# A change to a kernel

A Trainium2 kernel in raw Bass. Each change is traced through the code before it is run; then its result is given, and at the end why.

## The inputs

From the reference program:

~~~python
D_MODEL = 1024
BATCH = 1
SEQ = 256
DEPTH = 2
GRID_W = 64
NA_HEADS = 8
NA_HEAD_DIM = 64
NA_WIDTH = NA_HEADS * NA_HEAD_DIM
NA_ROWS = 8
NA_COLS = 16
Q_BLOCK_COLS = 16
KEY_BAND_COLS = Q_BLOCK_COLS + NA_COLS
N_COL_BLOCKS = GRID_W // Q_BLOCK_COLS
F_GROUPS = 4
F_GROUP_DIM = 128
F_WIDTH = F_GROUPS * F_GROUP_DIM
IN_COLS = 3 * NA_WIDTH + F_WIDTH + 2 * D_MODEL
D_FF = 2816
RMS_EPS = 1e-6
HEAD_DIM = 64
ROT_DIM = HEAD_DIM // 4
ROPE_THETA = 500000.0
NORM_EPS = 1e-6
Q_BLOCK = 128
SB_HEADS = 4
NSA_HEADS = 8
NSA_GROUPS = 2
NSA_HPG = NSA_HEADS // NSA_GROUPS
NSA_CMP_LEN = 32
NSA_CMP_STRIDE = 16
NSA_CMP_HIDDEN = 2 * HEAD_DIM
NSA_SEL_LEN = 64
NSA_SEL_N = 16
NSA_WINDOW = 512
NSA_FORCED_SCORE = 1.0e4
DSA_HEADS = 4
DSA_IDX_HEADS = 8
DSA_IDX_DIM = 32
DSA_IDX_ROT = DSA_IDX_DIM // 4
DSA_TOPK = 256
SB_W = SB_HEADS * HEAD_DIM
NSA_QW = NSA_HEADS * HEAD_DIM
NSA_KVW = NSA_GROUPS * HEAD_DIM
DSA_QW = DSA_HEADS * HEAD_DIM
D_IN = sum(IN_WIDTHS)
def setup_inputs(seed=0):
    out = dict(first_inputs(seed))
    for name, value in second_inputs(seed + 1).items():
        if name != "x":
            out[name + "_2"] = value
    return out
def setup_inputs(seed=0):
    import zlib
    import numpy as np
    out = dict(_drawn_inputs(seed))
    spreads = {}
    factors = {'ffn1_norm_2': 3.031,
     'nsa_q_norm_2': 8.0,
     'nsa_k_norm_2': 8.0,
     'dsa_q_norm_2': 8.0,
     'dsa_k_norm_2': 8.0,
     'ffn2_norm_2': 4.496}
    for name, (base, spread) in spreads.items():
        noise = np.random.default_rng([zlib.crc32(name.encode()), seed]).standard_normal(out[name].shape)
        drawn = base * np.exp(spread * noise) if base else spread * noise
        out[name] = jnp.asarray(drawn.astype(out[name].dtype))
    for name, factor in factors.items():
        out[name] = (out[name] * factor).astype(out[name].dtype)
    return out
~~~

## The kernel

This version passes the check below. Parts that the changes do not touch are left out, as marked.

~~~python
from contextlib import ExitStack
import numpy as np
from concourse import mybir
F32 = mybir.dt.float32
F32R = mybir.dt.float32r
ACT = mybir.ActivationFunctionType
ALU = mybir.AluOpType
AX = mybir.AxisListType
P = 128
D = 1024
KD = D // P
T = 256
# ... lines 13 to 36 left out
class Stream:
# ... lines 38 to 117 left out
    def chunk(self, pe, base, slot, c):
        part = c // 2
        if c != 1:
            pe.wait_ge(self.split[part], base + slot + 3)
        return self.parts(slot, c)
# ... lines 123 to 151 left out
def masked_scores(nc, out, neg_max, scores, bias, scale):
    return nc.vector.tensor_tensor_reduce(out, scores, bias, scale, 3.0e38, ALU.add, ALU.min,
                                          neg_max)
class Marks:
    def __init__(self, sem, prefix, totals, before=None):
# ... lines 157 to 162 left out
    def inc(self, instruction, name):
        self.made[name] += 1
        instruction.then_inc(self.sem[name], 1)
    def need(self, eng, layer, name, k):
        eng.wait_ge(self.sem[name], self.first[name] + layer * self.totals[name] + k)
# ... lines 168 to 207 left out
    s.py = [ps(f"ps_y{i}", [P, HALF], F32) for i in range(4)]
# ... lines 209 to 269 left out
def joint_gains(s):
# ... lines 271 to 277 left out
    nc.vector.tensor_scalar(s.joint_weights[:, :, 1], s.joint_weights[:, :, 1], EPS, None, ALU.add)
# ... lines 279 to 329 left out
def residual(s, w, n, j, came):
# ... lines 331 to 337 left out
    s.nc.vector.scalar_tensor_tensor(xs, y_region(s, c0, c1), factor, xs, ALU.mult,
                                     ALU.add).then_inc(s.x_ready, 1)
def enter(s, w, n, came):
    nc, dve = s.nc, s.nc.vector
    g = s.gains[n]
    def add(j):
# ... lines 344 to 351 left out
    add(0)
    add(1)
    low(0)
    add(2)
    low(1)
    add(3)
    low(2)
    low(3)
    add(4)
# ... lines 361 to 390 left out
def add_squares(s, n):
    nc, dve = s.nc, s.nc.vector
    for p in range(1, KD // 2):
# ... lines 394 to 396 left out
        nc.vector.tensor_tensor(s.squares[:, 0], s.squares[:, 0], s.squares[:, p],
                                ALU.add).then_inc(s.sums_ready, 2 if n == 0 and p == 3 else 1)
# ... lines 399 to 401 left out
    nc.vector.tensor_tensor(s.squares[:, 0, 0:T], s.squares[:, 0, 0:T], s.squares[:, 0, T:2 * T],
                            ALU.add).then_inc(s.sums_ready, 1)
# ... lines 404 to 485 left out
    gate, bank = w.parts(slot, 0), s.pj[slot % 2]
# ... lines 487 to 504 left out
def ffn_first(s, w, base, slot0, n):
    pe = s.nc.tensor
    gate0, up0 = w.chunk(pe, base, slot0, 0), w.chunk(pe, base, slot0, 1)
# ... lines 508 to 612 left out
def ffn_down(s, w, base, slot, h_count, stop=False):
    nc, pe = s.nc, s.nc.tensor
    hi, lo = w.chunk(pe, base, slot, 2)
# ... lines 616 to 684 left out
def ffn_vector(s, w, base, slot0, n, f, came):
    nc, dve = s.nc, s.nc.vector
    c0 = f * FC
    def add_gate(before, k):
        w.wait_taken(dve, base + before, slot0 + k, 0)
        p = k % 2
        nc.vector.tensor_reduce(s.act[:, p], s.pj[p][:].rearrange("p (j t) -> p t j", j=2), AX.X,
                                ALU.add).then_inc(s.gate_added, 1)
# ... lines 693 to 702 left out
    def add_up(before, k):
        w.wait_taken(dve, base + before, slot0 + k, 1)
        p = k % 2
        nc.vector.tensor_reduce(s.hid[:, p], s.pa[p][:].rearrange("p (j t) -> p t j", j=2), AX.X,
                                ALU.add).then_inc(s.up_added, 1)
# ... lines 708 to 787 left out
def normed_vector(s, mark, g, n, between=None):
# ... lines 789 to 811 left out
def normed_scalar(s, mark, layer, p0=0, p1=KD // 2):
# ... lines 813 to 819 left out
MIX1_TOTALS = dict(
# ... lines 821 to 824 left out
    summed=8, m_hi=8, m_ready=8, xn_raw=4, xn_hi=4, xn_ready=4)
# ... lines 826 to 842 left out
    m.gate = s.over
# ... lines 844 to 875 left out
def wide_part(s, w, base, slot0, q0, j, banks, xh, xl, n=None):
    q = q0 + j
    hi, lo = w.chunk(s.nc.tensor, base, slot0 + q // 3, q % 3)
# ... lines 879 to 894 left out
def project_out(s, merged_hi, merged_lo, w, base, slot0, q0, mark, layer):
    pe = s.nc.tensor
    for k in O_ORDER:
        q = q0 + k
        hi, lo = w.chunk(pe, base, slot0 + q // 3, q % 3)
# ... lines 900 to 912 left out
def mix1_tensor(s, m, mark, w, base, slot0, n, layer):
    nc, pe = s.nc, s.nc.tensor
    def need(name, k):
        mark.need(pe, layer, name, k)
# ... lines 917 to 960 left out
    def gate(idx):
        if idx >= 2:
            need("gate_ready", idx - 1)
        project(s, w, base, slot0, Q_GATE + idx, s.pj[idx % 2][:, 0:T])
# ... lines 965 to 991 left out
    def branch(c, j):
        q = Q_Y + c
        hi, lo = w.chunk(pe, base, slot0 + q // 3, q % 3)
# ... lines 995 to 1031 left out
def mix1_scalar(s, m, mark, w, base, slot0, n, layer):
    nc, act = s.nc, s.nc.scalar
    def need(name, k):
        mark.need(act, layer, name, k)
# ... lines 1036 to 1065 left out
    def gate(idx):
        q = Q_GATE + idx
        w.wait_taken(act, base, slot0 + q // 3, q % 3)
        mark.inc(nc.scalar.copy(m.gate[:, idx // 2, idx % 2], s.pj[idx % 2][:, 0:T]), "gate_ready")
# ... lines 1070 to 1087 left out
    for job in range(4):
# ... lines 1089 to 1104 left out
    for job in range(4, 8):
# ... lines 1106 to 1124 left out
    for c in range(KD):
        need("summed", c + 1)
# ... lines 1127 to 1134 left out
def mix1_vector(s, m, mark, w, base, slot0, n, layer):
    nc, dve = s.nc, s.nc.vector
    def need(name, k):
        mark.need(dve, layer, name, k)
# ... lines 1139 to 1201 left out
            mark.inc(nc.vector.tensor_tensor(m.ol[:, pair], out, m.oh[:, pair].bitcast(F32),
                                             ALU.subtract), "o_ready")
    for two in range(PAIRS // 2):
        job = 4 * two
        masked(job)
        masked(job + 1)
        masked(job + 2)
        probs(job)
        masked(job + 3)
        probs(job + 1)
        probs(job + 2)
        probs(job + 3)
        if two == 0:
            split(6)
            split(7)
            split(8)
        else:
            outs(0)
            split(9)
            split(10)
            low(1, 11)
            outs(1)
    def gated(c):
        q, b = Q_Y + c, c % 2
        need("sigmoid_ready", 2 * c + 2)
        w.wait_taken(dve, base, slot0 + q // 3, q % 3)
        mark.inc(nc.vector.tensor_tensor(m.gy[:, b].rearrange("p j t -> p (j t)"),
                                         m.gate[:, c].rearrange("p j t -> p (j t)"),
                                         s.pj[b][:], ALU.mult), "gated")
    def summed(c):
        need("gated", c + 1)
        mark.inc(nc.vector.tensor_tensor(m.m[:, c % 2], m.gy[:, c % 2, 0], m.gy[:, c % 2, 1],
                                         ALU.add), "summed")
    def merged_low(c):
        need("m_hi", c + 1)
        mark.inc(nc.vector.tensor_tensor(s.nl[:, c], m.m[:, c % 2], s.nh[:, c].bitcast(F32),
                                         ALU.subtract), "m_ready")
    for c in range(KD):
        gated(c)
        if c >= 1:
            merged_low(c - 1)
        summed(c)
        for part, slot in MERGE1_LOWS.get(c, ()):
            low(part, slot)
    low(0, 15)
    merged_low(KD - 1)
    low(1, 14)
    low(1, 15)
    low(0, 16)
def move_on(eng, sem, count, by):
    eng.wait_ge(sem, count)
    eng.sem_inc(sem, by)
GATES = 3 * KD
P2_SBQ, P2_WIDE, P2_CMP, P2_REST, P2_G0, P2_Y = 0, 4, 20, 24, 26, 50
P2_GATE = list(range(P2_G0, P2_Y))
P2_O = P2_Y + KD
UNSPLIT = ((1, 6), (0, 7), (1, 7))
UNSPLIT_AFTER = {(1, 5): 2, (0, 6): 1}
REST_SLOT = P2_REST // 3
NG = NSA_HEADS + DSA_HEADS + 2 * NSA_GROUPS + 1
NORM_W = NG * DH
ZN_DV, ZN_NVW = NORM_W, NORM_W + DH
ZN_W = ZN_NVW + NSA_GROUPS * DH
ZI_IK, ZI_IW, ZI_GATE, ZI_NVS, ZI_DK = 256, 288, 296, 320, 448
NQ_W, ROT = NSA_HEADS * DH, DH // 4
KD_AT = (NSA_HEADS + DSA_HEADS) * DH
NKV = 2 * NSA_GROUPS + 1
SBW = T + P
REPLACED = -3.0e38
NSA_JOBS = [(p, i, br) for p in range(NSA_HEADS // 2) for i in range(TT) for br in (1, 2)]
DSA_JOBS = [(p, i, 3) for i in range(TT) for p in range(DSA_HEADS // 2)]
JOBS = NSA_JOBS + DSA_JOBS
QUADS = len(JOBS) // 4
LOOP_GATE = GATES - len(JOBS)
def score_bank(s, job, e):
    r, width = job % 4, (JOBS[job][1] + 1) * P
    pair = (s.py[3], s.pa[1]) if r < 2 else (s.py[0], s.py[1])
    return pair[e][:, r % 2 * width:(r % 2 + 1) * width]
def quad_out(s, job):
    p, i, br = JOBS[job]
# ... lines 1282 to 1291 stand in the diff
    sk_ready=2, wide_ready=10, z_done=4, zm_ready=4, abs_ready=4, e_ready=4,
    l_ready=4, sp_ready=4, sp_hi=4, sp_lo=4, d_done=4, dm_ready=4, w_ready=4, osb_done=2, osb_hi=2, osb_ready=2,
    xg_done=1, xb_ready=1, gate_ready=24, hid_ready=2,
    part_ready=1, sum_done=1, silu_exp=1, cmp2_done=1, kc_raw=1, square_ready=4, ms_ready=2, root_ready=2, vec_step=64,
    iq_turned=1, iqd_ready=1, k_turned=1, q_turned=1, k_ready=1, kc_dup=1, iqT_done=1, ikT_done=1,
    iqT_ready=1, ikT_ready=1, qT_done=3, qT_ready=3, kT_done=3, kT_ready=3, kcT_done=1,
    kcT_ready=1, vbd_ready=1, gate_exp=1, gate_sig=1, idx_done=2, relu_ready=8, acc_ready=16,
    dbias_ready=2, cs_done=1, cs_ready=1, cexp_ready=1, cp_ready=1, pcT_done=1, pcT_ready=1,
    scores_done=20, biased=20, exp_ready=40, inv_sum=20,
    probs_ready=20, probsT_done=20, probsT_ready=20, pv_done=QUADS, o_hi=6, o_ready=6,
    sigmoid_ready=KD + 1, most_done=8, gated=8, last_gated=8, summed=16, m_hi=8, m_ready=8, xn_raw=4,
    xn_hi=4, xn_ready=4)
PAR2 = NORM_W + DH + 2 * DH + 2 * (CMP_LEN // 2)
def mix2_state(sb, s):
    zn = sb("m2_z_heads", [P, TT, ZN_W], F32)
    over = s.over[:].rearrange("p k j t -> p (k j t)")
    tmp = over[:, 0:TT * NORM_W]
    zv = sb("m2_z_sbv_cmp", [P, TT, HALF], F32)
    sq = sb("m2_sb_qT", [P, 2, T], F32)
    sk = sb("m2_sb_kT", [P, 2, T], F32)
    sw = sb("m2_weights", [P, 2, HALF], F32)
    sc = sb("m2_scores", [P, 2, HALF], F32)
    oh = sb("m2_attn_hi", [P, 8, T], F32R)
    ol = sb("m2_attn_lo", [P, 8, T], F32R)
    m = State()
    m.par = sb("m2_params", [P, PAR2], F32)
    m.sq = sq
    m.sk = sk
    m.zv = zv
    m.sc = sc
    m.sw = sw
    m.oh = oh
    m.ol = ol
    m.zi = sb("m2_z_index_v", [P, TT, ZI_DK], F32)
    m.zn = zn
    m.xb = over[:, 9 * T:9 * T + CH].rearrange("p (a o g c) -> p a o g c", a=2, o=16, g=2)
    m.squares = tmp[:, :].rearrange("p (i n) -> p i n", i=TT)
    rows = s.squares[:].rearrange("p i d -> p (i d)")
    m.ikdup = rows[:, 3 * T:4 * T].rearrange("p (i e d) -> p i e d", i=TT, e=4)
    m.vbd = s.hid[:].rearrange("p a (h d) -> p (a h) d", d=DH)
    few = sb("m2_probsT_few", [P, 2, 2, P], F32)
    m.pT = [few[:, 0], few[:, 1], s.over_h[:, 0], s.over_h[:, 1]]
    m.qT = sb("m2_qT", [P, 6, T], F32)
    m.kT = sb("m2_kT", [P, NKV, T], F32)
    m.iqT = sq
    m.pcT = sk[:, 0]
    m.ikT = rows[:, 4 * T:5 * T]
    m.relu = [sc[:, 0], sc[:, 1]] + [over[:, (8 + 2 * u) * T:(10 + 2 * u) * T] for u in range(4)]
    m.kcbd = sb("m2_kc_block", [P, NSA_GROUPS, 2, CB], F32)
    m.gate = ([s.squares[:].rearrange("p i d -> p (i d)")[:, g * T:] for g in range(8)]
             + [s.over[:].rearrange("p k j t -> p (k j t)")[:, g * T:] for g in range(16)])
    m.part = s.act[:, 0]
    m.sig = s.act[:, 1, 0:2 * NSA_GROUPS * CB]
    m.fold = sb("m2_fold", [P, 2 * CB], F32)
    m.hidk = sb("m2_hidden_k", [P, NSA_GROUPS * CB], F32)
    m.hidv = sb("m2_hidden_v", [P, NSA_GROUPS, 4, CB], F32)
    m.kc = sb("m2_kc", [2 * CB, DH], F32)
    m.kcs = sb("m2_kc_square", [2 * CB, DH], F32)
    m.kc2 = sb("m2_kc_twice", [2 * CB, 2, DH], F32)
    m.stat = sb("m2_stats", [P, 4, TT * NG], F32)
    m.kstat = sb("m2_kc_stats", [2 * CB, 4], F32)
    m.turn = [m.qT[:, j] for j in range(4)]
    m.turn_kc = [s.act[0:2 * CB, 1, j * DH:(j + 1) * DH] for j in range(4)]
    m.acc = sw[:, 0].rearrange("p (i t) -> p i t", i=TT)
    m.work = sw[:, 1].rearrange("p (i t) -> p i t", i=TT)
    m.scs = (sc[:, 0], sc[:, 1], zv[:, 0], zv[:, 1])
    m.dbias = s.act
    m.m8 = sb("m2_top8", [P, 8], F32)
    m.iws = sb("m2_index_w", [P, TT, IDX_HEADS], F32)
    m.gsig = sb("m2_branch_gates", [P, TT, 3 * NSA_HEADS], F32)
    m.cs = sk[:, 1].rearrange("p (i h c) -> p i h c", i=TT, c=CB)
    m.cmx = sb("m2_cmp_max", [P, 2, TT * NSA_HEADS], F32)
    m.nmax = sb("m2_neg_max", [P, 4, 2], F32)
    m.sum = sb("m2_exp_sum", [P, 4, 2], F32)
    m.inv = sb("m2_inv_exp_sum", [P, 4, 2], F32)
    m.gy = zv[:, :].rearrange("p a (b t) -> p a b t", b=2)
    m.gz = sw[:, :].rearrange("p a (b t) -> p a b t", b=2)
    m.m = [zn[:, c // 4, c % 4 * T:(c % 4 + 1) * T] for c in range(KD)]
    m.causal = sb("m2_causal", [P, TT, T], F32)
    m.sbmask = sb("m2_sb_mask", [P, SBW], F32)
# ... lines 1372 to 1381 left out
def mix2_tensor(s, m, mark, w, base, slot0, n, layer):
    nc, pe = s.nc, s.nc.tensor
    def need(name, k):
        mark.need(pe, layer, name, k)
    def gate(g, between=None):
        if g < 2:
            need("dm_ready", 3 + g)
        else:
            need("gate_ready", g - 1)
        if g == 0:
            need("ikT_ready", 1)
        project(s, w, base, slot0, P2_GATE[g], s.pj[g % 2][:, 0:T], between=between)
# ... lines 1394 to 1430 left out
    q0, q1 = w.chunk(pe, base, slot0, 0), w.chunk(pe, base, slot0, 1)
# ... lines 1432 to 1445 left out
    k0 = w.chunk(pe, base, slot0, 2)
# ... lines 1447 to 1618 left out
        for job in jobs:
# ... lines 1620 to 1623 left out
        for job in jobs:
# ... lines 1625 to 1638 left out
        for job in range(4 * quad, 4 * quad + 4):
# ... lines 1640 to 1647 left out
    def branch(c, ks):
        q = P2_Y + c
        hi, lo = w.chunk(pe, base, slot0 + q // 3, q % 3)
# ... lines 1651 to 1662 left out
    for quad in range(QUADS):
# ... lines 1664 to 1666 left out
        gate(LOOP_GATE + 4 * quad)
        gate(LOOP_GATE + 4 * quad + 1)
        turn(4 * quad)
        turn(4 * quad + 1)
        gate(LOOP_GATE + 4 * quad + 2)
        turn(4 * quad + 2)
        gate(LOOP_GATE + 4 * quad + 3)
# ... lines 1674 to 1683 left out
    for c in range(2, KD):
        need("gated", c - 1)
        branch(c, range(6))
        need("last_gated", c - 1)
        branch(c, (6, 7))
    project_out(s, s.nh, s.nl, w, base, slot0, P2_O, mark, layer)
def mix2_scalar(s, m, mark, w, base, slot0, n, layer):
    nc, act = s.nc, s.nc.scalar
    fed = [6]
    def need(name, k):
        mark.need(act, layer, name, k)
    def chunk(q, wait=True):
        while fed[0] <= q:
            part, slot = (1, fed[0] // 3 + 1) if fed[0] % 3 == 0 else (0, fed[0] // 3 + 2)
            if fed[0] % 3 == 2 and slot == REST_SLOT:
                w.early_hi(act, base, slot0 + slot)
            elif fed[0] % 3 != 1 and (part, slot) not in UNSPLIT:
                w.round_hi(act, part, base, slot0 + slot, 1 + UNSPLIT_AFTER.get((part, slot), 0),
                           1 if (part, slot) == (0, REST_SLOT + 1) else 2)
            fed[0] += 1
        if wait:
            w.wait_taken(act, base, slot0 + q // 3, q % 3)
    def gate_out(g):
        q = P2_GATE[g]
        w.wait_taken(act, base, slot0 + q // 3, q % 3)
        mark.inc(nc.scalar.copy(m.gate[g][:, 0:T], s.pj[g % 2][:, 0:T]), "gate_ready")
    def gate(g):
        chunk(P2_GATE[g], False)
        gate_out(g)
    def wide(b, dests):
        if b < 4:
            chunk(P2_WIDE + 4 * b + 3)
# ... lines 1716 to 1752 left out
    wide(0, [m.zv[:, i] for i in range(TT)])
    chunk(P2_WIDE + 4, False)
    sb_softplus(0)
    wide(1, [m.zi[:, i] for i in range(TT)])
    chunk(P2_WIDE + 8, False)
    sb_weights(0)
    need("wide_ready", 4)
    mark.inc(nc.scalar.activation(m.gsig[:], m.zi[:, :, ZI_GATE:ZI_NVS], ACT.Exp, scale=-1.0),
             "gate_exp")
    wide(2, [m.zn[:, i, HALF:2 * HALF] for i in range(TT)])
    need("wide_ready", 6)
    squares_of(NSA_HEADS, NG)
    sb_softplus(2)
    chunk(P2_CMP, False)
    wide(3, [m.zn[:, i, 0:HALF] for i in range(TT)])
    need("wide_ready", 8)
    squares_of(0, NSA_HEADS)
    sb_weights(2)
    act.wait_ge(w.split[1], base + slot0 + (P2_CMP + 3) // 3 + 3)
    mark.inc(nc.scalar.copy(m.part, s.pa[1][:, 0:T]), "part_ready")
    need("iqT_done", 1)
    mark.inc(nc.scalar.copy(m.iqT[:].rearrange("p a t -> p (a t)"), s.pa[0][:]), "iqT_ready")
    need("ikT_done", 1)
    mark.inc(nc.scalar.copy(m.ikT, s.pj[0][:, 0:T]), "ikT_ready")
    chunk(P2_CMP + 1, False)
    need("sum_done", 1)
    mark.inc(nc.scalar.activation(m.sig, s.pa[1][:, 0:4 * CB], ACT.Exp, scale=-1.0), "silu_exp")
    wide(4, [m.zn[:, i, NORM_W:ZN_W] for i in range(TT)])
    need("ms_ready", 1)
    mark.inc(nc.scalar.activation(m.stat[:, 2], m.stat[:, 1], ACT.Sqrt), "root_ready")
    chunk(P2_CMP + 3, False)
    need("ms_ready", 2)
    mark.inc(nc.scalar.activation(m.kstat[:, 2:3], m.kstat[:, 1:2], ACT.Sqrt), "root_ready")
    gate_out(0)
    need("idx_done", 1)
    for e in range(4):
        mark.inc(nc.scalar.activation(m.relu[e // 2][:, e % 2 * T:(e % 2 + 1) * T],
                                      s.py[e][:, 0:T], ACT.Relu), "relu_ready")
    gate(1)
    need("idx_done", 2)
    for e in range(4):
        mark.inc(nc.scalar.activation(m.relu[2 + e], s.py[e][:], ACT.Relu), "relu_ready")
    for b in range(3):
        if b == 1:
            gate(2)
        need("kT_done", b + 1)
        for e in range(2):
            rows = slice(e * DH, (e + 1) * DH)
            j0, j1 = max(2 * b - 1 + e, 0), min(2 * b + 1 + e, NKV)
            at = (j0 + 1 - e - 2 * b) * T
            last = nc.scalar.copy(m.kT[rows, j0:j1], s.py[b][rows, at:at + (j1 - j0) * T]
                                  .rearrange("p (a t) -> p a t", a=j1 - j0))
        mark.inc(last, "kT_ready")
    for c3, bank in enumerate((3, 0, 1)):
        if c3 == 2:
            w.wait_taken(act, base, slot0 + P2_GATE[3] // 3, P2_GATE[3] % 3)
            mark.inc(nc.scalar.copy(m.gate[3][:, 0:T], s.pj[1][:, 0:T]), "gate_ready")
        need("qT_done", c3 + 1)
        mark.inc(nc.scalar.copy(m.qT[:, 2 * c3:2 * c3 + 2].rearrange("p a t -> p (a t)"),
                                s.py[bank][:]), "qT_ready")
    chunk(P2_GATE[3], False)
    need("cs_ready", 1)
    mark.inc(nc.scalar.activation(m.cs[:], m.cs[:], ACT.Exp), "cexp_ready")
    def sigmoids(c):
        need("gate_ready", 3 * c + 3)
        for g, width in ((3 * c, 3),) if c != 2 else ((6, 2), (8, 1)):
            at = m.gate[g][:, 0:width * T]
            mark.inc(nc.scalar.activation(at, at, ACT.Sigmoid), "sigmoid_ready")
    def turned(job):
        r, width = job % 4, 2 * (JOBS[job][1] + 1) * P
        if job >= 4:
            need("pv_done", job // 4)
        need("probsT_done", (job if r > 1 else job | 1) + 1)
        mark.inc(nc.scalar.copy(m.pT[r].rearrange("p j q -> p (j q)"),
                                s.py[2][:, (r == 1) * 2 * P:][:, 0:width]), "probsT_ready")
    def exponents(job):
        r, kw = job % 4, (JOBS[job][1] + 1) * P
        need("biased", job + 1)
        for e in range(2):
            at = m.scs[r][:, e * kw:(e + 1) * kw]
# ... lines 1833 to 1841 stand in the diff
        gate(LOOP_GATE + 4 * quad + 2)
        turned(4 * quad + 2)
        if quad == QUADS - 1:
            sigmoids(0)
        gate(LOOP_GATE + 4 * quad + 3)
        turned(4 * quad + 3)
        if quad == 0:
            need("pcT_done", 1)
            mark.inc(nc.scalar.copy(m.pcT[:], s.pa[0][:, 0:T]), "pcT_ready")
    w.round_hi(act, 0, base, slot0 + 18)
    sigmoids(1)
    for c in range(KD):
        need("summed", 2 * c + 2)
        mark.inc(nc.scalar.copy(s.nh[:, c], m.m[c]), "m_hi")
        if c + 2 < KD:
            sigmoids(c + 2)
        if c in MERGE2_CASTS:
            part, slot = MERGE2_CASTS[c]
            w.round_hi(act, part, base, slot0 + slot)
    w.round_hi(act, 0, base, slot0 + 22)
def mix2_vector(s, m, mark, w, base, slot0, n, layer):
    nc, dve = s.nc, s.nc.vector
    def need(name, k):
        mark.need(dve, layer, name, k)
    def step(ins):
        mark.inc(ins, "vec_step")
        mark.after(dve, "vec_step")
    def after(name):
        mark.after(dve, name)
    def low(part, slot):
        w.rest(nc.vector, part, base + slot0 + slot, slot % 2)
    slot1 = base + slot0 + 1
    w.rest_half(nc.vector, slot1, 1, 0, s.half_hi, HALF_AT[n] + 1, s.half_split)
    enter(s, w, n, (base, slot0 - 1, 2, 0.5))
    add_squares(s, n)
    w.rest(nc.vector, 1, base + slot0, 0)
    inverse(s, n)
    w.rest_half(nc.vector, slot1, 1, 1, w.hi_done[0], slot1 + 1, w.split[0])
    inverse_rows(s, n)
    dve.wait_ge(s.rbc_ready, spread_count(n))
    for j in range(2):
        w.wait_taken(dve, base, slot0, j)
        nc.vector.scalar_tensor_tensor(m.sq[:, j], s.pj[j][:, 0:T], SCALE, s.rbc[:],
                                       ALU.mult, ALU.mult)
    w.rest(nc.vector, 1, base + slot0 + 1, 1)
    for j, slot, c in ((1, 1, 0), (0, 0, 2)):
        w.wait_taken(dve, base, slot0 + slot, c)
        mark.inc(nc.vector.tensor_tensor(m.sk[:, j], s.pa[j][:, 0:T], s.rbc[:], ALU.mult),
                 "sk_ready")
    w.rest(nc.vector, 0, base + slot0 + 2, 0)
    normed_vector(s, mark, s.gains[n], n)
    w.rest(nc.vector, 1, base + slot0 + 2, 0)
    w.rest(nc.vector, 0, base + slot0 + 3, 1)
    dve.wait_ge(s.consts2_loaded, 16 * CONSTS2)
    if layer == 0:
        nc.vector.tensor_copy(m.trir[:], m.tri[:])
        nc.vector.tensor_reduce(m.fold[:], s.ident[:].rearrange("p (r c) -> p c r", c=2 * CB), AX.X,
                                ALU.add).then_inc(s.fold_made, 1)
    def masked(h0):
        for h in (h0, h0 + 1):
            z, a = m.sc[:, h % 2, 0:SBW], m.sw[:, h % 2, 0:SBW]
            need("z_done", h + 1)
            if h >= 2:
                need("d_done", h - 1)
                need("osb_done", 1)
            mark.inc(nc.vector.tensor_tensor(z, s.pj[h % 2][:, 0:SBW], m.sbmask[:], ALU.add),
                     "zm_ready")
            after("zm_ready")
            mark.inc(nc.vector.scalar_tensor_tensor(a, z, -1.0, z, ALU.mult, ALU.max), "abs_ready")
    def softplus(h0):
        for h in (h0, h0 + 1):
            z, a = m.sc[:, h % 2, 0:SBW], m.sw[:, h % 2, 0:SBW]
            need("l_ready", h + 1)
            mark.inc(nc.vector.scalar_tensor_tensor(a, z, 0.0, a, ALU.max, ALU.add), "sp_ready")
        for h in (h0, h0 + 1):
            need("sp_ready", h + 1)
            mark.inc(nc.vector.tensor_copy(m.sph[h % 2][:, 0:SBW], m.sw[:, h % 2, 0:SBW]), "sp_hi")
        for h in (h0, h0 + 1):
            need("sp_hi", h + 1)
            mark.inc(nc.vector.tensor_tensor(
                m.spl[h % 2][:, 0:SBW], m.sw[:, h % 2, 0:SBW],
                m.sph[h % 2][:, 0:SBW].bitcast(F32), ALU.subtract), "sp_lo")
    def tails(h0):
        for h in (h0, h0 + 1):
            need("d_done", h + 1)
            z = m.sc[:, h % 2, 0:SBW]
            mark.inc(nc.vector.tensor_tensor(z, s.pj[h % 2][:, 0:SBW], z, ALU.add), "dm_ready")
# ... lines 1929 to 1934 left out
    def turn(x, half, cos, sin, name, bufs):
# ... lines 1936 to 1949 left out
        mark.inc(nc.vector.tensor_tensor(x2, t[2], t[3], ALU.add), name)
# ... lines 1951 to 1959 left out
    def head_sums(h0, h1):
        sums = m.stat[:, 0].rearrange("p (i g) -> p i g", i=TT)
        return nc.vector.tensor_reduce(
            sums[:, :, h0:h1], m.squares[:, :, h0 * DH:h1 * DH].rearrange(
                "p i (g f) -> p i g f", f=DH), AX.X, ALU.add)
# ... lines 1965 to 1985 left out
    for a in range(2):
        for half in range(2):
            pos = m.par[:, pe_col + a * 16 + half * 8:pe_col + a * 16 + half * 8 + 8]
            last = nc.vector.tensor_tensor(
# ... lines 1990 to 1992 left out
                ALU.add)
# ... lines 1994 to 2003 left out
    step(nc.vector.tensor_scalar(m.gsig[:], m.gsig[:], 1.0, None, ALU.add))
# ... lines 2005 to 2022 left out
    mark.inc(nc.vector.tensor_scalar(m.stat[:, 1], m.stat[:, 0], 1.0 / DH, EPS, ALU.mult, ALU.add),
             "ms_ready")
    need("silu_exp", 1)
    step(nc.vector.tensor_scalar(m.sig, m.sig, 1.0, None, ALU.add))
# ... lines 2027 to 2034 left out
    def accumulate(i, h):
# ... lines 2036 to 2043 left out
        else:
            after("acc_ready")
            ins = nc.vector.scalar_tensor_tensor(acc, relu, wh, acc, ALU.mult, ALU.add)
# ... lines 2047 to 2050 left out
    step(nc.vector.tensor_reduce(m.kstat[:, 0:1], m.kcs[:], AX.X, ALU.add))
    mark.inc(nc.vector.tensor_scalar(m.kstat[:, 1:2], m.kstat[:, 0:1], 1.0 / DH, EPS, ALU.mult,
                                     ALU.add), "ms_ready")
# ... lines 2054 to 2088 left out
    def sort_round(i, r):
        kw = (i + 1) * P
        acc, work, causal = m.acc[:, i, 0:kw], m.work[:, i, 0:kw], m.causal[:, i, 0:kw]
        if r == 0:
            after("acc_ready")
            step(nc.vector.tensor_tensor(acc, acc, causal, ALU.add))
# ... lines 2095 to 2099 left out
        if r == TOPK // 8 - 1:
            step(nc.vector.tensor_scalar(work, work, 0.5 * REPLACED, MASKED, ALU.is_gt, ALU.mult))
            mark.inc(nc.vector.tensor_tensor(m.dbias[:, i, 0:kw], work, causal, ALU.add),
# ... lines 2103 to 2119 left out
    def compressed():
        need("cexp_ready", 1)
        step(nc.vector.tensor_reduce(m.cmx[:, 1], cs, AX.X, ALU.add))
# ... lines 2123 to 2130 left out
        p, i, br = JOBS[job]
        r, kw = job % 4, (i + 1) * P
        need("scores_done", (job | 1) + 1)
        if job >= 4:
            need("probsT_done", job - 3)
        bias = (m.dbias if br == 3 else m.causal)[:, i, 0:kw]
        head = 2 * p + (NSA_HEADS if br == 3 else 0)
        for e in range(2):
            at = slice(e * kw, (e + 1) * kw)
            last = masked_scores(nc, m.scs[r][:, at], m.nmax[:, r, e:e + 1],
                                 score_bank(s, job, e), bias, qscale[:, i, head + e:head + e + 1])
        mark.inc(last, "biased")
    def probs(job):
        p, i, br = JOBS[job]
        r, kw = job % 4, (i + 1) * P
        need("exp_ready", 2 * job + 2)
        mark.inc(nc.vector.reciprocal(m.inv[:, r], m.sum[:, r]), "inv_sum")
        after("inv_sum")
        for e in range(2):
            at = m.scs[r][:, e * kw:(e + 1) * kw]
            col = (2 * p + e) * 3 + br
            last = nc.vector.tensor_scalar(
                at, at, m.inv[:, r, e:e + 1], None if br == 3 else m.gsig[:, i, col:col + 1],
                ALU.mult, ALU.bypass if br == 3 else ALU.mult)
        mark.inc(last, "probs_ready")
    def outs(quad):
        need("pv_done", quad + 1)
        for n in range(1 if quad < QUADS - 1 else 2):
            at, out = (slice(0, P), 2 + quad + n), s.pa[n][:, 0:T]
            mark.inc(nc.vector.tensor_copy(m.oh[at], out), "o_hi")
            after("o_hi")
            mark.inc(nc.vector.tensor_tensor(m.ol[at], out, m.oh[at].bitcast(F32),
                                             ALU.subtract), "o_ready")
    def lows(of_quad):
        for part, slot in of_quad:
            w.rest(nc.vector, part, base + slot0 + slot, slot % 2)
    assert sum(SORTS) == TT * (TOPK // 8) and 4 * len(SORTS) <= len(NSA_JOBS)
    for quad in range(QUADS):
        job = 4 * quad
        if quad == 0:
            after("acc_ready")
        if job == len(NSA_JOBS):
            after("dbias_ready")
        for r in range(4):
            masked_job(job + r)
        probs(job)
        probs(job + 1)
        lows(MIDDLE_LOWS[quad])
        probs(job + 2)
        if quad >= 1:
            outs(quad - 1)
        probs(job + 3)
        if quad == 0:
            lows(LATE_LOWS[quad])
            compressed()
        if quad < len(SORTS):
            for r in range(sum(SORTS[:quad]), sum(SORTS[:quad + 1])):
                sort_round(*divmod(r, TOPK // 8))
        if quad >= 1:
            lows(LATE_LOWS[quad])
    def gate_most(c):
        need("sigmoid_ready", c + 1 if c < 2 else c + 2)
        need("most_done", c + 1)
        mark.inc(nc.vector.tensor_tensor(m.gy[:, c % 2].rearrange("p j t -> p (j t)"),
                                         m.gate[3 * c][:, 0:2 * T], s.pj[c % 2][:], ALU.mult), "gated")
    def sum_most(c):
        need("gated", c + 1)
        mark.inc(nc.vector.tensor_tensor(m.gz[:, c % 2, 1], m.gy[:, c % 2, 0], m.gy[:, c % 2, 1],
                                         ALU.add), "summed")
    def gate_last(c):
        q = P2_Y + c
        w.wait_taken(dve, base, slot0 + q // 3, q % 3)
        mark.inc(nc.vector.tensor_tensor(m.gz[:, c % 2, 0], m.gate[3 * c + 2][:, 0:T],
                                         s.pa[c % 2][:, 0:T], ALU.mult), "last_gated")
    gate_most(0)
    sum_most(0)
    outs(QUADS - 1)
    def low(part, slot):
        w.rest(nc.vector, part, base + slot0 + slot, slot % 2)
    def merged_low(c):
# ... lines 2211 to 2227 stand in the diff
        merged_low(c)
    low(0, 21)
    merged_low(KD - 1)
    low(1, 20)
    low(1, 21)
    low(0, 22)
PAR1 = 3 * KD + 2 * KD
SLOTS1 = 2 * FC + MIX1_SLOTS
SLOTS2 = 2 * FC + MIX2_SLOTS
PAR = 3 * KD
SLOTS2_AT = LAYERS * SLOTS1
CONSTS1 = 4
CONSTS2 = 8
X2 = 3 * LAYERS
HALF_AT = {n: k for k, n in enumerate(
    [n for n in range(X2) if n % 3 != 1] + [X2 + n for n in range(3 * LAYERS)])}
def build(nc, a):
    with ExitStack() as ctx:
        def sb(name, shape, dt):
            return ctx.enter_context(nc.sbuf_tensor(name, shape, dt))
        def ps(name, shape, dt):
            return ctx.enter_context(nc.psum_tensor(name, shape, dt))
        def sem(name):
            return ctx.enter_context(nc.semaphore(name))
        w = Stream(nc, sb, sem, a["stream"])
        s = shared_state(nc, sb, ps, sem)
        s.par1_all = sb("params1_all", [P, LAYERS, PAR1], F32)
        s.par2_all = sb("params2_all", [P, LAYERS, PAR], F32)
        s.fgain = sb("final_gain", [P, KD], F32)
        s.gains = {n: (s.par1_all if n < X2 else s.par2_all)[
            :, n % X2 // 3, n % 3 * KD:(n % 3 + 1) * KD] for n in range(X2 + 3 * LAYERS)}
        s.mixer_loaded = sem("mixer_loaded")
        s.order = sem("order")
        s.consts2_loaded, s.zeroed = sem("consts2_loaded"), sem("zeroed")
        s.fold_made = sem("fold_made")
        inputs_loaded, s.consts_loaded = sem("inputs_loaded"), sem("consts_loaded")
        s.ready, stored = sem("consts_made"), sem("stored")
        mark1 = Marks(sem, "m1_", MIX1_TOTALS)
        mark2 = Marks(sem, "m2_", MIX2_TOTALS, mark1)
        sb("gap_mixers", [P, 24], F32)
        with ExitStack() as own:
            m1 = mix1_state(lambda name, shape, dt: own.enter_context(nc.sbuf_tensor(name, shape, dt)), s)
        with ExitStack() as own:
            m2 = mix2_state(lambda name, shape, dt: own.enter_context(nc.sbuf_tensor(name, shape, dt)), s)
        s.first_rows = m2.sc[:, 0, T:2 * T]
        s.gains[X2] = m2.sc[:, 1, 0:KD]
        s.joint_weights = m2.sc[:, 1, KD:3 * KD].rearrange("p (k j) -> p k j", j=2)
        s.eps_square = m2.sc[:, 1, 3 * KD:3 * KD + 1]
        s.x_came = [sem(f"x_came{j}") for j in range(KD // 2)]
        s.lead_came = [sem(f"lead_came{j}") for j in range(4)]
        s.lead_hi, s.lead_lo = sem("lead_hi"), sem("lead_lo")
        s.ident_came = sem("ident_came")
        s.ident_rounded = sem("ident_rounded")
        s.half_hi = sem("half_hi")
        later_loads = ((m1.dft_t[:], a["dft_t"]), (m1.dft_c[:], a["dft_c"]),
                       (s.par2_all[:], a["gains2"]), (s.fgain[:], a["final_gain"]))
        consts2 = ((m2.causal, "causal"), (m2.sbmask, "sbmask"), (m2.tri, "tri"),
                   (m2.cmask, "cmask"), (m2.hmask, "hmask"), (m2.rope, "rope"),
                   (m2.ropei, "ropei"), (m2.ropec, "ropec"))
        block = ctx.enter_context(nc.Block())
        def load_x(eng, j):
            eng.dma_start(s.x[:, 2 * j:2 * j + 2], a["x"][:, 2 * j:2 * j + 2]).then_inc(
                s.x_came[j], 16)
        @block.sync
        def _(sp):
            load_x(sp, 0)
            w.first_load(sp, 0, s.lead_came[0])
            w.first_load(sp, 2, s.lead_came[1])
            w.first_load(sp, 1, s.lead_came[2])
            w.first_load(sp, 3, w.loaded[0][0])
            w.second_load(sp, 0, s.lead_came[3])
            w.second_load(sp, 1, w.loaded[0][1])
            w.load(sp, 1, 0, 0)
            w.load(sp, 0, 2, 0)
            w.load(sp, 1, 1, 1)
            for layer in range(LAYERS):
                base = layer * SLOTS1
                ahead = 2 if layer == 0 else 0
                w.load_slots(sp, base + ahead, FC - ahead)
                sp.wait_ge(s.x_ready, NS * (3 * layer + 1))
# ... lines 2308 to 2400 left out
    gate, up, down = columns(w_in[:, :DFF]), columns(w_in[:, DFF:]), row_chunks(w_out)
# ... lines 2402 to 2471 left out
def kernel(**inputs):
# ... lines 2473 to 2487 left out
    for n, chunk in enumerate(chunks):
        stream[n // 3, :, n % 3 * CH:n % 3 * CH + chunk.shape[1]] = chunk
# ... lines 2490 to 2513 left out
~~~

## The check

Each version is built for the chip and then run in the instruction-level simulator with its race detector on. The run must end, and the outputs must be finite and agree with the reference within bounds. A version can fail by a data race, a semaphore race, a deadlock, NaN or inf, wrong values, a read of memory that it has not written, or a refusal by the build. The simulator fills memory that was never written with NaN and refuses most reads of bytes that still belong to an earlier tile.

## Change 1, to the kernel above

~~~diff
--- before.py
+++ after.py
@@ -1282,10 +1282,11 @@
     return s.pa[p if br == 3 else 0][:, i * P:(i + 1) * P]
 MERGE2_CASTS = {0: (1, 18), 1: (0, 19), 3: (1, 19), 4: (0, 20), 5: (1, 20), 6: (0, 21), 7: (1, 21)}
 MERGE2_LOWS = {1: ((0, 18),), 3: ((1, 18),), 4: ((0, 19),), 6: ((1, 19), (0, 20))}
+LATE_TOTAL = 4
 MERGED_LOWS = {1: 0, 2: 1, 5: 2, 7: 3}
 MIDDLE_LOWS = {0: ((1, 10),), 1: ((1, 11), (0, 12)), 2: ((0, 13), (1, 13)), 3: ((1, 14), (0, 15)),
-               4: ((1, 15),)}
-LATE_LOWS = {0: ((0, 11),), 1: ((1, 12),), 2: ((0, 14),), 3: ((0, 16),),
+               4: ((0, 16),)}
+LATE_LOWS = {0: ((0, 11),), 1: ((1, 12),), 2: ((0, 14),), 3: ((1, 15),),
              4: ((1, 16), (0, 17), (1, 17))}
 SORTS = (3, 4, 5, 4)
 MIX2_TOTALS = dict(
@@ -1833,9 +1834,15 @@
             mark.inc(nc.scalar.activation(at, at, ACT.Exp, scale=-1.0, bias=m.nmax[:, r, e:e + 1],
                                           accum_out=m.sum[:, r, e:e + 1]), "exp_ready")
     for quad in range(QUADS):
-        for job in range(4 * quad, 4 * quad + 4):
+        for job in range(4 * quad, 4 * quad + 3):
             exponents(job)
-        gate(LOOP_GATE + 4 * quad)
+        if quad == 0:
+            gate_out(LOOP_GATE)
+        exponents(4 * quad + 3)
+        if quad == 0:
+            chunk(P2_GATE[LOOP_GATE], False)
+        else:
+            gate(LOOP_GATE + 4 * quad)
         gate(LOOP_GATE + 4 * quad + 1)
         turned(4 * quad)
         turned(4 * quad + 1)
@@ -2211,17 +2218,22 @@
         need("m_hi", c + 1)
         mark.inc(nc.vector.tensor_tensor(s.nl[:, c], m.m[c], s.nh[:, c].bitcast(F32),
                                          ALU.subtract), "m_ready")
+    def total(c):
+        need("last_gated", c + 1)
+        need("summed", 2 * c + 1)
+        mark.inc(nc.vector.tensor_tensor(m.m[c], m.gz[:, c % 2, 1], m.gz[:, c % 2, 0], ALU.add), "summed")
     for c in range(KD):
         if c >= 1:
             gate_most(c)
         gate_last(c)
+        if c == LATE_TOTAL + 1:
+            total(LATE_TOTAL)
         if c >= 1:
             sum_most(c)
         if c in MERGED_LOWS:
             merged_low(MERGED_LOWS[c])
-        need("last_gated", c + 1)
-        need("summed", 2 * c + 1)
-        mark.inc(nc.vector.tensor_tensor(m.m[c], m.gz[:, c % 2, 1], m.gz[:, c % 2, 0], ALU.add), "summed")
+        if c != LATE_TOTAL:
+            total(c)
         for part, slot in MERGE2_LOWS.get(c, ()):
             low(part, slot)
     for c in range(4, KD - 1):
~~~

### Trace

1. Hunks in diff order.
- `LATE_TOTAL = 4` is a new module constant.
- `MIDDLE_LOWS[4]` becomes `((0, 16),)` and `LATE_LOWS[3]` becomes `((1, 15),)`. This swaps two `w.rest` calls on the vector queue and touches weight lows, `hi_done` and `split`.
- Scalar loop: in quad 0, `gate_out(4)` moves between `exponents(2)` and `exponents(3)`, and its `chunk` follows `exponents(3)`. It touches `pj[0]`, `m.gate[4]` and `gate_ready`.
- Vector tail: the final add becomes `total(c)`. `total(4)` moves into trip 5, after `gate_last(5)` and before `sum_most(5)`. It touches `gz`, `m.m[4]`, `summed` and `last_gated`.

2. Constants. `NSA_JOBS` has 4·2·2 = 16 entries and `DSA_JOBS` 4, so QUADS = 5 and LOOP_GATE = 24 − 20 = 4. Gate g uses q = 26 + g, so quad k holds gates 4+4k to 7+4k. In `chunk`, `fed[0] % 3 == 0` rounds (1, fed//3+1), and remainder 2 rounds (0, fed//3+2).

3. Swapped lows: are the counts per part still in order? `pe.wait_ge(self.split[part], base + slot + 3)` counts each part alone. On the vector queue, part 1 goes 14, 15, 16 and part 0 goes 15, 16, 17, before and after the change. The merged sequence is now (1,14), (0,15), (1,15), (0,16), which is the scalar rounding order at q = 39, 41, 42, 44. No per-part count changes meaning.

4. Can the vector queue block on (1,15) in quad 3? Its high half is rounded when `chunk` reaches q = 42, which is gate 16, the first gate of quad 3. The scalar queue gets there after `exponents(12..15)`, which need `biased` up to 16. The vector queue issues all four `masked_job` calls first. The old (0,16) in this place needed q = 44, a later gate, so the new requirement is earlier on the scalar queue.

5. Does any consumer come too early? Slot 15 chunk 2 is q = 47, gate 21, in quad 4, so its low is now made one quad ahead. Slot 16 chunk 0 is q = 48, gate 22. The tensor queue issues `gate(LOOP_GATE + 4 * quad + 2)` after `turn(16)` and `turn(17)` and before `turn(18)`. The vector queue issues (0,16) after `probs(17)` and before `probs(18)`. Those probs need `exp_ready` 34 and 36 only, and the high half dates from quad 3. There is no cycle on these lines.

6. A loader effect: could the later (0,16) hold back a load that the scalar queue waits for before the vector queue arrives? The bodies of `w.load`, `w.rest` and `w.round_hi` are left out. If a load of (0,18) is held until (0,16) is split, and (1,17) queues behind it, the scalar queue would meet (1,17) at q = 48, gate 22 of quad 4. `exponents(16..19)` are issued before that. The vector middle lows of quad 4 need `exponents(16)` and `exponents(17)`, `scores_done` of at most 20 and earlier rounds, plus `probsT_done` of at most 16, which is quad 3 work. Even under that reading the chain runs one way.

7. Scalar `gate_out(4)` ahead of `exponents(3)`: could it wait for something that needs `exponents(3)`? It waits for the tensor queue to have taken q = 30, slot 10 chunk 0. The tensor gate needs `gate_ready` 3 from gates 0 to 2, all copied earlier, and `split[0]` for slot 10. The high half of (0,10) is rounded at q = 26. Its low is in no loop table, since the tables begin with (1,10), (0,11), so it belongs ahead of the loop in lines left out. The three tensor lines before `gate(LOOP_GATE + 4 * quad)` are left out. What is printed shows `exponents(2)` already requiring `masked_job(2)`, whose wait `(job | 1) + 1` is `scores_done` 4. So the scores of all four jobs are finished by then.

8. Does the early copy overwrite live bytes? `m.gate[4]` is `squares` columns 4T to 5T, the bytes of `m.ikT`. The tensor queue reads `ikT` for the index scores, and the scalar queue passed `need("idx_done", 2)` long before. `biased` 3 also places the vector work before the loop earlier. `pj[0]` is read after the taken wait, and ScalarE may read PSUM. The next user of `pj[0]`, gate 6, needs `gate_ready` 5, which this copy makes.

9. Is (1,11) rounded later than before? `chunk(P2_GATE[LOOP_GATE], False)` stands straight after `exponents(3)`, where `gate` used to begin. Gates 0 to 4 still increment `gate_ready` in order on one engine. Quads 1 to 4 keep four exponents and then `gate`.

10. `summed` by hand. `sum_most(0)` makes 1 and `total(0)` makes 2. After `total(3)` the count is 8. Trip 4: `sum_most(4)` makes 9. Trip 5: `total(4)` needs `summed` 9 and `last_gated` 5, and makes 10; `sum_most(5)` makes 11; `total(5)` needs 11 and makes 12. Trip 7 ends at 16. The scalar wait `2 * c + 2` at c = 4 is 10, met by `total(4)` and nothing earlier. The sum of increments is still 16.

11. Can trip 5 start without `total(4)`? `gate_most(5)` needs `sigmoid_ready` 7. Counts after sigmoids 0, 1, 2, 3, 4, 5 are 1, 2, 4, 5, 6, 7. `sigmoids(5)` is issued at scalar c = 3, after `summed` 8. `branch(5, ...)` needs `gated` 4 and `last_gated` 4, from `gate_most(3)` and `gate_last(3)`. `sigmoids(6)` at scalar c = 4 needs 10 and is wanted only in trip 6. No wait in trip 5 before `total(4)` depends on it.

12. `gz` reuse with the moved wait. `gate_last(5)` writes `gz[1,0]`, which `total(3)` reads. Formerly `total(4)` with its `summed` 9 wait stood between them. The Trainium skill's VectorE page says its pipeline drain does not by itself make a same-engine read-after-write safe; for this write-after-read too a semaphore chain is looked for. `total(3)` makes 8, the scalar queue waits for 8 before `sigmoids(5)`, and `gate_most(5)` waits for that: ordered. `total(4)` reads `gz[0]`; trip 5 writes only `gz[1]`. `gate_last(6)` rewrites `gz[0,0]` after `total(5)`, whose wait for 11 covers `total(4)` at 10.

13. Other readers. `m.m[4]` is a distinct `zn` region; the scalar copy waits for 10, and `merged_low(4)` comes after the loop with `m_hi` 5. `low(0,19)` at the end of trip 4 needs the cast of scalar c = 1, after `summed` 4. `low(1,19)` and `low(0,20)` in trip 6 need casts at scalar c = 3 and c = 4, so `summed` 10 at most. All are already made.

14. Operands of `total` are SBUF F32 at the same partitions, as in the removed lines, and no storage grows. The riskiest new access is the `gate_last(5)` write to `gz[1,0]` ahead of `total(4)`. It is closed by `need("sigmoid_ready", c + 1 if c < 2 else c + 2)` through scalar `need("summed", 2 * c + 2)` at c = 3. The tensor lines left out before the first loop gate and the weight stream bodies remain small unknowns. The forecast is a pass.

Verdict before the run: it passes the check (chance of passing: 90 in 100).

### Result

The version passed the check. It also gave the right result on a Trainium2 chip.

## Why change 1 passed

A near version failed with a data race:

~~~text
RaceCondition: Single-core race (core 0)
READ(m2_z_heads) without proper synchronization with prior op WRITE(m2_z_heads) which is DVE instruction #1761, but this READ is only synchronized with DVE instructions through #1759.
Prior Instruction I-5327 : DVE TensorTensor wait:S[m1_summed]>=25 out=[dt.float32@m2_z_heads_set+1280:[[2560, 128], [1, 256]]] in=[dt.float32@m2_weights_set+256:[[1024, 128], [1, 256]], dt.float32@m2_weights_set:[[1024, 128], [1, 256]]] op=AluOpType.add  update:S[m1_summed]++1
[cut]
~~~

From that version to this one:

~~~diff
--- before.py
+++ after.py
@@ -2227,10 +2227,10 @@
             gate_most(c)
         gate_last(c)
+        if c == LATE_TOTAL + 1:
+            total(LATE_TOTAL)
         if c >= 1:
             sum_most(c)
         if c in MERGED_LOWS:
             merged_low(MERGED_LOWS[c])
-        if c == LATE_TOTAL + 1:
-            total(LATE_TOTAL)
         if c != LATE_TOTAL:
             total(c)
~~~

The easiest place to break is the shared count `summed`, which both `sum_most` and `total` raise. Before copying `m.m[4]`, the scalar queue waits for `need("summed", 2 * c + 2)`, which is 10 at c = 4. After trip 4 without its total, the count is 9. Here `total(LATE_TOTAL)` stands ahead of `sum_most(c)` in trip 5, so the tenth increment comes from the write of `m.m[4]` itself, and `sum_most(5)` makes 11.

In the near version `sum_most(5)` came first. It made 10, released the scalar copy, and `total(4)` wrote only afterwards, as 11.

The message fits. The written address is `m2_z_heads_set+1280`; a row of `zn` holds 1280 elements, so this is `zn[:, 1, 0:T]`, the slice of `m.m[4]`. Its wait of 25 is `total(4)`'s 9 on a first value of 16. The read was ordered only through #1759 and the write is #1761, which leaves room for `merged_low(2)` between them. The reader is not named; it is likely `nc.scalar.copy(s.nh[:, c], m.m[c])`.

The deciding rule, that a counted wait is met by whichever increments arrive, comes from the code.

The trace in hindsight. The forecast was right. Step 10 decided it: it counted 9, 10, 11, 12 through trip 5 and tied the scalar wait for 10 to `total(4)`, the order the near version broke. Step 14 chose the `gz[1,0]` overwrite as the riskiest access; the chain of step 12 closes that on recount, through `summed` 8 and `sigmoid_ready` 7. Step 6 rested on a guess about unseen loader bodies and step 7 partly on left-out tensor and vector lines. The pass settles both doubts for this run: no deadlock or race came from the swapped lows or from the early `gate_out(4)`, and the chip's result was right too.

To carry over. When an increment is moved among others on one shared semaphore, recount which instruction makes each awaited value, and check that the one reaching the consumer's threshold is the write it reads, a later compute instruction of the same engine, or one issued behind a wait or drain that covers the write.
